# A change to a kernel

A Trainium2 kernel in Tile for eight cores. Each change is traced through the code before it is run; then its result is given, and at the end why.

## The inputs

From the reference program:

~~~python
D_MODEL = 1024
BATCH = 1
SEQ = 1024
DEPTH = 1
GRID_W = 64
CTX_LEN = 256
HEAD_DIM = 64
ATTN_HEADS = 8
ATTN_KV_HEADS = 2
GQA_GROUP = ATTN_HEADS // ATTN_KV_HEADS
RET_HEADS = 8
ATTN_WIDTH = ATTN_HEADS * HEAD_DIM
KV_WIDTH = ATTN_KV_HEADS * HEAD_DIM
RET_WIDTH = RET_HEADS * HEAD_DIM
MIX_WIDTH = ATTN_WIDTH + RET_WIDTH
IN_PROJ_WIDTH = ATTN_WIDTH + 2 * KV_WIDTH + 4 * RET_WIDTH
SPLITS = (ATTN_WIDTH, ATTN_WIDTH + KV_WIDTH, ATTN_WIDTH + 2 * KV_WIDTH,
          ATTN_WIDTH + 2 * KV_WIDTH + RET_WIDTH, ATTN_WIDTH + 2 * KV_WIDTH + 2 * RET_WIDTH,
          ATTN_WIDTH + 2 * KV_WIDTH + 3 * RET_WIDTH)
FFN_HIDDEN = -(-8 * D_MODEL // (3 * 256)) * 256
N_MOD = 6
QBLOCK = 128
RET_CHUNK = 128
ROPE_BASE = 10000.0
ATTN_SCALE = HEAD_DIM ** -0.5
EPS = 1e-6
kernel_name = 'hybrid_gqa_retention_dit_block'
_drawn_inputs = setup_float32
def setup_float32(seed: int = 0) -> dict:
    key = jax.random.key(0)
    ks = jax.random.split(key, 18)
    D = D_MODEL
    nrm = lambda k, shape: jax.random.normal(k, shape, jnp.float32)
    w = lambda k, shape, fan_in, g=1.0: nrm(k, shape) * (g * fan_in ** -0.5)
    gain = lambda k, shape: 1.0 + 0.05 * nrm(k, shape)
    gammas = 1.0 - 2.0 ** (-5.0 - jnp.arange(RET_HEADS, dtype=jnp.float32))
    base = jnp.log(-jnp.log(gammas))
    return {
        'x': nrm(ks[0], (BATCH, SEQ, D)),
        'c': nrm(ks[1], (BATCH, D)),
        'ctx': nrm(ks[2], (BATCH, CTX_LEN, D)),
        'c_ctx': nrm(ks[3], (D,)),
        'w_mod': w(ks[4], (DEPTH, D, N_MOD * D), D, 0.5),
        'b_mod': 0.02 * nrm(ks[5], (DEPTH, N_MOD * D)),
        'g_pre_mix': gain(ks[6], (DEPTH, D)),
        'g_post_mix': gain(ks[7], (DEPTH, D)),
        'g_pre_ffn': gain(ks[8], (DEPTH, D)),
        'g_post_ffn': gain(ks[9], (DEPTH, D)),
        'w_in': w(ks[10], (DEPTH, D, IN_PROJ_WIDTH), D),
        'q_norm_g': gain(ks[11], (DEPTH, HEAD_DIM)),
        'k_norm_g': gain(ks[12], (DEPTH, HEAD_DIM)),
        'ret_decay_fwd': base + 0.1 * nrm(ks[13], (DEPTH, RET_HEADS)),
        'ret_decay_bwd': base + 0.1 * nrm(ks[14], (DEPTH, RET_HEADS)),
        'w_out': w(ks[15], (DEPTH, MIX_WIDTH, D), MIX_WIDTH),
        'w_ffn_in': w(ks[16], (DEPTH, D, 2 * FFN_HIDDEN), D),
        'w_ffn_out': w(ks[17], (DEPTH, FFN_HIDDEN, D), FFN_HIDDEN),
    }
def setup_float32(seed=0):
    import zlib
    import numpy as np
    out = dict(_drawn_inputs(seed))
    spreads = {}
    factors = {'g_post_mix': 3.746,
     'g_pre_ffn': 2.991,
     'g_post_ffn': 3.8,
     'q_norm_g': 8.0,
     'k_norm_g': 8.0}
    for name, (base, spread) in spreads.items():
        noise = np.random.default_rng([zlib.crc32(name.encode()), seed]).standard_normal(out[name].shape)
        drawn = base * np.exp(spread * noise) if base else spread * noise
        out[name] = __import__('jax').numpy.asarray(drawn.astype(out[name].dtype))
    for name, factor in factors.items():
        out[name] = (out[name] * factor).astype(out[name].dtype)
    return out
def setup_inputs():
    return {k: jnp.asarray(v).astype(jnp.bfloat16) for k, v in setup_float32(0).items()}
~~~

## The kernel

This version passes the check below. Parts that the changes do not touch are left out, as marked.

~~~python
import numpy as np
import concourse.bass as bass
from concourse import mybir
from concourse.libnrt import PhysicalAddress, get_dma_mask_from_physical, logical_to_physical_core_id
BF = mybir.dt.bfloat16
H16 = mybir.dt.float16
F32 = mybir.dt.float32
ACT = mybir.ActivationFunctionType
OP = mybir.AluOpType
AX = mybir.AxisListType
ET = mybir.EngineType
EPS = 1e-6
D = 1024
HID = 2816
ALL = [list(range(8))]
DEPTH = 3
WBUFS = 17
def input_shard_spec():
    eight = ("core_a", "core_b", "hbm")
    return {
        "x": (None, eight, None),
        "c": (None, eight),
        "c_ctx": (eight,),
        "w_mod": (None, eight, None),
    }
def _tables():
# ... lines 27 to 35 left out
    posrow = np.concatenate([np.tile(p + 1, (64, 1)), np.tile(128 - p, (64, 1))], axis=0)
    posc = -np.stack([127 - p, p, 255 - p, 127 - p, p, 128 + p, p, p], axis=1)
    tab = np.concatenate([np.eye(128), np.maximum(i - j, 0), np.maximum(j - i, 0), posrow, posc], axis=1)
    return rope, tab.astype(ml_dtypes.bfloat16)
def kernel(tc, ins, outs):
    nc = tc.nc
    V, S, G, T = nc.vector, nc.scalar, nc.gpsimd, nc.tensor
# ... lines 43 to 51 left out
    ):
        n = [0]
        def sb(shape, dt, name, tag=None):
            return cp.tile(shape, dt, name=name, tag=tag or name)
        def tmp(shape, dt, tag, bufs=2):
            n[0] += 1
            return kp.tile(shape, dt, name=f"{tag}_{n[0]}", tag=tag, bufs=bufs)
        def psB(shape=(128, 512), dt=F32, hint="psB"):
            n[0] += 1
            return pp.tile(list(shape), dt, name=f"{hint}{n[0]}", tag="B", bufs=8)
        modr = sb([128, 8, 32], F32, "modr")
        modr2 = sb([128, 8, 32], F32, "modr2")
        KX = sb([65, 8, 256], H16, "KX")
        VX = sb([128, 8, 130], BF, "VX")
        KVr = sb([128, 8, 64], BF, "KVr")
        STr = sb([128, 8, 64], BF, "STr")
# ... lines 68 to 75 left out
        ):
            sems = list(cc.sems)
            def bcast(dst, src, repeat=None, rearrange=None):
                s = sems.pop(0)
                kw = dict(repeat=repeat) if repeat else dict(rearrange=rearrange)
                inc = cc.remote_dma_broadcast_einops(dst, src, remote_sem=s, **kw)
                cc.wait_inc(s, inc, acquire=[dst])
            issued = []
            def dep(d, on, why):
                tc.add_manual_dep(d.ins, on.ins.name, mybir.DependencyInfo(mybir.DependencyClass.Sync, mybir.DependencyReason.DATA), reason=why)
            def wload(dst, src, after=None):
                d = nc.sync.dma_start(out=dst, in_=src)
                if len(issued) >= DEPTH:
                    dep(d, issued[-DEPTH], "pace the weight stream")
                if after is not None:
                    dep(d, after, "behind an exchange")
                issued.append(d)
            def wtile():
                n[0] += 1
                return wp.tile([128, 2048], BF, name=f"w{n[0]}", tag="w")
            def wpiece(src, after=None):
                t = wtile()
                wload(t[:].rearrange("p (k n) -> p k n", k=src.shape[1]) if len(src.shape) == 3 else t[:], src, after)
                return t
            def wblock(src, c0, after=None):
                return [wpiece(src[:, 4 * h:4 * h + 4, c0:c0 + 512], after if h == 0 else None) for h in range(2)]
# ... lines 102 to 115 left out
            tab = sb([128, 520], BF, "tab")
            S.dma_start(out=tab[:], in_=tab_d[:, :])
            dec = sb([128, 18], BF, "dec")
# ... lines 119 to 122 left out
            ropet = sb([128, 128], F32, "ropet")
            G.dma_start(out=ropet[:], in_=rope_d[bass.ds(pid * 128, 128), :])
            G.dma_start(out=dec[:, 16:17], in_=ins["ret_decay_fwd"][0, bass.ds(pid, 1)].partition_broadcast(128))
            G.dma_start(out=dec[:, 17:18], in_=ins["ret_decay_bwd"][0, bass.ds(pid, 1)].partition_broadcast(128))
            KC = sb([65, 2, 256], H16, "KC")
            vpay = sb([128, 2, 65], BF, "vpay")
            VC = sb([128, 2, 2, 65], BF, "VC")
            V.memset(KX[64:65], 1.0)
            V.memset(KC[64:65], 1.0)
            V.memset(vpay[:, :, 64:65], 1.0)
            V.memset(VC[:, :, :, 64:65], 1.0)
            epst = sb([128, 1], F32, "epst")
# ... lines 135 to 137 left out
            ln8 = sb([128, 1], F32, "ln8")
            V.memset(ln8[:], float(np.log(0.125)))
            ident = tab[:, 0:128]
            identh = sb([128, 128], H16, "identh")
            def warm(ps, count):
                w = ps.shape[-1] if len(ps.shape) == 2 else None
                for _ in range(count):
                    T.matmul(ps[:, 0:512], ident, tab[:, 0:512], start=True, stop=True, skip_group_check=True)
            def rstd(ss, width):
                r = tmp([128, width], F32, f"rstd{width}", bufs=4)
                m = tmp([128, width], F32, f"ms{width}", bufs=4)
                S.activation(m[:], ss, ACT.Ln, bias=epst[:])
                S.activation(r[:], m[:], ACT.Exp, scale=-0.5)
                return r
            def sumsq(src, s):
                junk = tmp([128, D], BF, "junk", bufs=1)
                S.activation(junk[:, 0:src.shape[-1]], src, ACT.Square, scale=1.0 / 32, accum_out=s)
# ... lines 155 to 158 left out
            V.reciprocal(ce[:], ce[:])
            V.tensor_tensor(csil[:], ce[:], ccol[:], OP.mult)
            V.tensor_copy(identh[:], ident)
            psm = psB([128, 16, 2])
            for b in range(16):
                T.matmul(psm[:, b, :], wm1[:, b * 128:(b + 1) * 128], csil[:], start=(b == 0), stop=True, skip_group_check=True)
            mod1 = sb([128, 32], F32, "mod1")
# ... lines 166 to 170 left out
            nc.sync.dma_start(out=gqk[:, 64:128], in_=ins["k_norm_g"][0].partition_broadcast(128))
            nc.sync.dma_start(out=gqk[:, 0:64], in_=ins["q_norm_g"][0].partition_broadcast(128))
            w_qa = wblock(win, 0)
            ct = sb([128, 2, D], BF, "ct", tag="s4a")
            wload(ct[:], ins["ctx"][0].rearrange("(t p) d -> p t d", p=128))
            def xhat(src):
                s = tmp([128, 1], F32, "ss", bufs=4)
                sumsq(src, s[:])
                r = rstd(s[:], 1)
                xh = tmp([128, D], H16, "xh", bufs=3)
                V.tensor_scalar(xh[:], src, r[:], None, OP.mult)
                return xh
            def transposes(xh):
                pt = psB([128, 8, 128], H16)
                for k in range(8):
                    T.transpose(pt[:, k, :], xh[:, k * 128:(k + 1) * 128], identh[:])
                return pt
            chT = sb([128, 8, 2, 128], H16, "chT")
            xh = xhat(xt[:])
            vT = sb([128, 80], F32, "vT")
            ptv = psB([128, 80], BF)
            T.transpose(ptv[:], vecs[0:80, :], tab[0:80, 0:80])
            S.activation(vT[:], ptv[:], ACT.Copy)
            ptx = [psB([128, 4, 128], H16) for _ in range(2)]
            for k in range(8):
                T.transpose(ptx[k // 4][:, k % 4, :], xh[:, k * 128:(k + 1) * 128], identh[:])
            m1 = sb([128, 2, 8, 2], F32, "m1")
# ... lines 198 to 200 left out
            Am = sb([128, 8, 2], F32, "Am")
            V.scalar_tensor_tensor(Am[:], m1[:, 1], 1.0, vT[:, 48:56].unsqueeze(2).to_broadcast([128, 8, 2]), OP.add, OP.mult)
            hT = sb([128, 8, 128], H16, "hT", tag="s2b")
            hcT = sb([128, 8, 256], H16, "hcT", tag="s4c")
            for k in range(8):
                if k < 4:
                    V.tensor_scalar(hT[:, k, :], ptx[0][:, k, :], Am[:, k, 0:1], m1[:, 0, k, 0:1], OP.mult, OP.add)
                else:
                    S.activation(hT[:, k, :], ptx[1][:, k - 4, :], ACT.Identity, scale=Am[:, k, 0:1], bias=m1[:, 0, k, 0:1])
            lg = sb([128, 18], F32, "lg")
            S.activation(lg[:, 0:16], dec[:, 0:16], ACT.Exp)
            lgcol = sb([128, 8], F32, "lgcol")
            A1 = sb([128, 8, 128], F32, "A1", tag="s4b")
            A2 = sb([128, 8, 128], F32, "A2", tag="s4a")
            D1 = sb([128, 8, 128], F32, "D1", tag="hid")
            b3 = lambda ap, m: ap.unsqueeze(m).to_broadcast([128, 8, 128])
            G.tensor_copy(lgcol[0:64, :], lg[0:64, 0:8])
            G.tensor_copy(lgcol[64:128, :], lg[64:128, 8:16])
            G.tensor_tensor(A1[:], b3(tab[:, 128:256], 1), b3(lg[:, 0:8], 2), OP.mult)
            Cq, Sq, Ck, Sk = (sb([128, 64], H16, f"rt{i}") for i in range(4))
            def rope_tab(Ct, St, o):
                V.tensor_tensor(Ct[:], ropet[:, 0:64], gqk[:, o:o + 64], OP.mult)
                V.tensor_tensor(St[:, 0:32], ropet[:, 64:96], gqk[:, o + 32:o + 64], OP.mult)
                V.tensor_tensor(St[:, 32:64], ropet[:, 96:128], gqk[:, o:o + 32], OP.mult)
            crs = []
            def ctx_stat(t):
                s = tmp([128, 1], F32, "ss", bufs=4)
                sumsq(ct[:, t, :], s[:])
                crs.append(rstd(s[:], 1))
            def ctx_hat(t):
                xh = tmp([128, D], H16, "xh", bufs=3)
                V.tensor_scalar(xh[:], ct[:, t, :], crs[t][:], None, OP.mult)
                ch.append(xh)
# ... lines 234 to 236 left out
            rope_tab(Cq, Sq, 0)
            gkh = sb([128, 64], H16, "gkh")
            G.tensor_copy(gkh[:], gqk[:, 64:128])
            posc = sb([128, 8], F32, "posc")
            G.tensor_copy(posc[:], tab[:, 512:520])
            ropeb = sb([128, 2, 128], BF, "ropeb")
            G.tensor_copy(ropeb[:, 0, :], ropet[:])
            G.tensor_scalar(ropeb[:, 1, :], ropet[:], 0.125, None, OP.mult)
            def proj(w, ncol, lhs=None, pre=0):
                ps = psB([128, 512], hint="proj")
                warm(ps, pre)
                for k in range(8):
                    if len(w) == 2:
                        r = w[k // 4][:, (k % 4) * 512:(k % 4) * 512 + 512]
                    else:
                        r = w[0][:, k * 256:(k + 1) * 256]
                    T.matmul(ps[:, 0:ncol], hT[:, k, :] if lhs is None else lhs(k), r, start=(k == 0), stop=(k == 7))
                return ps
            def heads(ap):
                return ap.rearrange("p (h e) -> p h e", e=64)
            def squares(ps, H):
                sq = tmp([128, H, 64], F32, f"sq{H}", bufs=1 if H > 2 else 3)
                S.activation(sq[:], ps, ACT.Square, scale=0.125)
                return sq
            def head_ss(sq, H):
                ss = tmp([128, H], F32, f"ssh{H}", bufs=4)
                V.tensor_reduce(ss[:], sq[:], AX.X, OP.add)
                return ss
            def rope(dst, src, Ct, St, H, dt, tag, E=V):
                t1 = tmp([128, H, 64], dt, f"{tag}1", bufs=1)
                t2 = tmp([128, H, 64], dt, f"{tag}2", bufs=1)
                E.tensor_tensor(t1[:], src, Ct.unsqueeze(1).to_broadcast([128, H, 64]), OP.mult)
                for h in range(2):
                    E.tensor_tensor(t2[:, :, 32 * h:32 * h + 32], src[:, :, 32 - 32 * h:64 - 32 * h],
                                    St[:, 32 * h:32 * h + 32].unsqueeze(1).to_broadcast([128, H, 32]), OP.mult)
                E.tensor_tensor(dst, t1[:], t2[:], OP.add)
# ... lines 273 to 280 left out
            rope(krope[:], kraw[:], Ck[:], Sk[:], 2, H16, "rk")
            kn = tmp([128, 2, 64], H16, "kn")
            g_k = V.tensor_tensor(kn[:], krope[:], r[:].unsqueeze(2).to_broadcast([128, 2, 64]), OP.mult)
            pq = proj(w_qa, 512)
            sqq = squares(heads(pq[:]), 8)
            qraw = tmp([128, 8, 64], H16, "qraw", bufs=1)
            S.activation(qraw[:], heads(pq[:]), ACT.Copy)
# ... lines 288 to 291 left out
            V.tensor_copy(kpay[:], pt[:].rearrange("p a b -> p (a b)"))
            bcast(KX[0:64], kpay[:], repeat="R p f -> S p R f")
            bcast(VX[:], vpay[:].rearrange("p a b -> p (a b)"), repeat="R p f -> S p R f")
            w_kr = wblock(win, 1280)
            w_vr = wblock(win, 1792, g_k)
            w_own = sb([128, 8, 128], BF, "w_own")
            G.dma_start(out=w_own[:, :, 0:64], in_=win[:, :, bass.ds(pid * 64 + 1280, 64)])
            G.dma_start(out=w_own[:, :, 64:128], in_=win[:, :, bass.ds(pid * 64 + 1792, 64)])
            G.tensor_tensor(A2[:], b3(tab[:, 256:384], 1), b3(lg[:, 8:16], 2), OP.mult)
            G.tensor_tensor(A1[:], A1[:], A2[:], OP.add)
            G.tensor_tensor(D1[:], b3(tab[:, 384:512], 1), b3(lgcol[:], 2), OP.mult)
            w_gr = wblock(win, 2304)
            w_qr = wblock(win, 768)
            wm2 = [wpiece(wmod[:, 2048 * (1 + i):2048 * (2 + i)]) for i in range(2)]
            w_o = [wblock(wo, 512 * b) for b in range(2)]
            ssq = head_ss(sqq, 8)
            rq = rstd(ssq[:], 8)
            for t in range(2):
                ctx_stat(t)
            qrope = tmp([128, 8, 64], H16, "qrope", bufs=1)
            rope(qrope[:], qraw[:], Cq[:], Sq[:], 8, H16, "rq")
            qn = tmp([128, 8, 64], H16, "qn", bufs=1)
            V.tensor_tensor(qn[:], qrope[:], rq[:].unsqueeze(2).to_broadcast([128, 8, 64]), OP.mult)
            def context_h(ks, E):
                for k in ks:
                    src = chT[:, k].rearrange("p t q -> p (t q)")
                    if E is S:
                        S.activation(hcT[:, k, :], src, ACT.Identity, scale=Am[:, k, 1:2], bias=m1[:, 0, k, 1:2])
                    else:
                        E.tensor_scalar(hcT[:, k, :], src, Am[:, k, 1:2], m1[:, 0, k, 1:2], OP.mult, OP.add)
            dcT = sb([128, 8, 128], BF, "dcT")
            mask = sb([128, 8, 128], BF, "mask")
            def spin(count):
                warm(psB(hint="wm"), count)
            krr = sb([128, 8, 64], BF, "krr")
            kd = sb([128, 8, 2, 64], BF, "kd", tag="s2c")
            wk = sb([128, 8, 2], F32, "wk")
            vr = sb([128, 8, 64], BF, "vr")
            krw = tmp([128, 8, 64], BF, "krw", bufs=1)
            def ret_k():
                pkr = proj(w_kr, 512)
                S.activation(krw[:], heads(pkr[:]), ACT.Copy)
                rope(krr[:], krw[:], ropeb[:, 1, 0:64], ropeb[:, 1, 64:128], 8, BF, "rr", E=G)
                for d in range(2):
                    S.activation(wk[:, :, d], lg[:, 8 * d:8 * d + 8], ACT.Exp, scale=posc[:, d:d + 1])
                for d in range(2):
                    G.tensor_tensor(kd[:, :, d, :], krr[:], wk[:, :, d:d + 1].to_broadcast([128, 8, 64]), OP.mult)
            vrw = tmp([128, 8, 64], BF, "vrw", bufs=1)
            vsum = tmp([128, 8], F32, "vsum", bufs=1)
            QT = sb([65, 8, 128], H16, "QT")
            for hf in range(2):
                pt = psB([64, 4, 128], H16)
                for h in range(4):
                    T.transpose(pt[:, h, :], qn[:, 4 * hf + h, :], identh[:])
                if hf == 0:
                    V.tensor_copy(QT[0:64, 0:4], pt[:])
                else:
                    S.activation(QT[0:64, 4:8], pt[:], ACT.Copy)
            for t in range(2):
                ctx_hat(t)
            def ctx_T(t):
                ptc = transposes(ch[t])
                S.activation(chT[:, :, t, :], ptc[:], ACT.Copy)
            E1 = tmp([128, 8, 128], BF, "xh", bufs=3)
            def masks():
                S.activation(E1[:], A1[:], ACT.Exp, scale=-1.0)
                S.activation(dcT[:], D1[:], ACT.Exp, scale=-1.0)
                G.tensor_tensor(mask[:], E1[:], ident.unsqueeze(1).to_broadcast([128, 8, 128]), OP.add)
            def ret_v():
                pvr = proj(w_vr, 512)
                S.activation(vrw[:], heads(pvr[:]), ACT.Copy)
            def ret_vc():
                V.tensor_reduce(vsum[:], vrw[:], AX.X, OP.add)
                V.tensor_scalar(vsum[:], vsum[:], 1.0 / 64, None, OP.mult)
                G.tensor_tensor(vr[:], vrw[:], vsum[:].unsqueeze(2).to_broadcast([128, 8, 64]), OP.subtract)
# ... lines 367 to 369 left out
            def score_x(h, bs=(0, 1)):
                for b in bs:
                    ps = psB(hint="S")
                    T.matmul(ps[:], QT[0:64, h, :], KXv[0:64, 4 * b:4 * b + 4, h // 4, :], start=True, stop=True)
                    V.tensor_reduce(mx3[:, h, b:b + 1], ps[:], AX.X, OP.max)
            def score_c(h2):
                ps = psB([128, 2, 256], hint="SC")
                for u in range(2):
                    h = 2 * h2 + u
                    T.matmul(ps[:, u, :], QT[0:64, h, :], KC[0:64, h // 4, :], start=(u == 0), stop=True, skip_group_check=True)
                V.tensor_reduce(mx3[:, 2 * h2:2 * h2 + 2, 2], ps[:], AX.X, OP.max)
            def row_max(kv):
                hs = slice(4 * kv, 4 * kv + 4)
                mm = tmp([128, 4], F32, "mm")
                V.tensor_reduce(mm[:], mx3[:, hs, :], AX.X, OP.max)
                V.tensor_scalar(mxn[:, hs], mm[:], -1.0, None, OP.mult)
            def max_row(kv):
                hs = slice(4 * kv, 4 * kv + 4)
                pm = psB([128, 4, 128], hint="pm")
                for u in range(4):
                    T.matmul(pm[64:65, u, :], mxn[:, 4 * kv + u:4 * kv + u + 1], identh[:], start=(u == 0), stop=True, skip_group_check=True)
                S.activation(QT[64:65, hs, :], pm[64:65], ACT.Copy)
            mixT = sb([128, 8, 128], BF, "mixT")
            att = sb([128, 8, 64], BF, "att")
            def attend(kv, fill):
                hs = slice(4 * kv, 4 * kv + 4)
                po = psB([128, 4, 65], hint="po")
                pts = {}
                for kt in range(12):
                    if kt < 10:
                        ps = psB([128, 512], hint="ST")
                        kl = KC[:, kv, kt * 128:(kt + 1) * 128] if kt < 2 else KXv[:, kt - 2, kv, :]
                        T.matmul(ps[:], kl, QT[:, hs, :], start=True, stop=True)
                        PT = tmp([128, 4, 128], BF, "PT", bufs=4)
                        S.activation(PT[:], ps[:].rearrange("p (h q) -> p h q", h=4), ACT.Exp)
                        pts[kt] = PT
                    for f in fill.get(kt, ()):
                        f()
                    if kt > 1:
                        j = kt - 2
                        vv = VC[:, j, kv, :] if j < 2 else VX[:, j - 2, 65 * kv:65 * kv + 65]
                        for u in range(4):
                            T.matmul(po[:, u, :], pts[j][:, u, :], vv, start=(j == 0 and u == 0), stop=(j == 9), skip_group_check=True)
                return po
            def att_norm(kv, po):
                hs = slice(4 * kv, 4 * kv + 4)
                rs = tmp([128, 4, 1], F32, "rs")
                V.reciprocal(rs[:], po[:, :, 64:65])
                V.tensor_tensor(att[:, hs, :], po[:, :, 0:64], rs[:].to_broadcast([128, 4, 64]), OP.mult)
            def att_T(kv):
                pt = psB([128, 2, 128], BF)
                for j in range(2):
                    T.transpose(pt[:, j, :], att[:, 4 * kv + 2 * j:4 * kv + 2 * j + 2, :].rearrange("p a b -> p (a b)"), ident)
                S.activation(mixT[:, 2 * kv:2 * kv + 2, :], pt[:], ACT.Copy)
            knc = []
            def ctx_kv(t):
                pc = proj(w_kv, 256, lambda k, t=t: hcT[:, k, t * 128:(t + 1) * 128])
                sq = squares(heads(pc[:, 0:128]), 2)
                S.activation(VC[:, t, :, 0:64], heads(pc[:, 128:256]), ACT.Copy)
                ss = head_ss(sq, 2)
                cps[t] = (pc, rstd(ss[:], 2))
            cps = {}
            def ctx_kn(t):
                pc, r = cps[t]
                kc1 = tmp([128, 2, 64], H16, "kc1")
                V.tensor_tensor(kc1[:], heads(pc[:, 0:128]), r[:].unsqueeze(2).to_broadcast([128, 2, 64]), OP.mult)
                k2 = tmp([128, 2, 64], H16, "knc")
                V.tensor_tensor(k2[:], kc1[:], gkh[:].unsqueeze(1).to_broadcast([128, 2, 64]), OP.mult)
                knc.append(k2)
            def ctx_kT(t):
                pt = psB([64, 2, 128], H16)
                for h in range(2):
                    T.transpose(pt[:, h, :], knc[t][:, h, :], identh[:])
                S.activation(KC[0:64, :, t * 128:(t + 1) * 128], pt[:], ACT.Copy)
            kdc = sb([128, 2, 2, 64], BF, "kdc")
            vrc = sb([128, 2, 64], BF, "vrc")
            vcs = sb([128, 2], F32, "vcs")
            stf = sb([128, 8, 64], F32, "stf", tag="s2e")
            stb = sb([128, 8, 64], BF, "stb")
            wc = sb([128, 2, 2], F32, "wc")
            gam = sb([128, 1], F32, "gam")
            def own_tables():
                S.activation(lg[:, 16:18], dec[:, 16:18], ACT.Exp)
                for d in range(2):
                    S.activation(gam[64 * d:64 * d + 64, :], lg[64 * d:64 * d + 64, 16 + d:17 + d], ACT.Exp, scale=-128.0)
                    for t in range(2):
                        S.activation(wc[:, d, t:t + 1], lg[:, 16 + d:17 + d], ACT.Exp, scale=posc[:, 2 + 2 * d + t:3 + 2 * d + t], bias=ln8[:])
            def own_proj(t):
                po = psB([128, 128])
                for k in range(8):
                    T.matmul(po[:], hcT[:, k, t * 128:(t + 1) * 128], w_own[:, k, :], start=(k == 0), stop=(k == 7))
                for d in range(2):
                    S.activation(kdc[:, t, d, :], po[:, 0:64], ACT.Copy, scale=wc[:, d, t:t + 1])
                ops_[t] = po
            ops_ = {}
            def own_v(t):
                po = ops_[t]
                V.tensor_reduce(vcs[:, t:t + 1], po[:, 64:128], AX.X, OP.add)
                V.tensor_scalar(vcs[:, t:t + 1], vcs[:, t:t + 1], 1.0 / 64, None, OP.mult)
                V.tensor_scalar(vrc[:, t, :], po[:, 64:128], vcs[:, t:t + 1], None, OP.subtract)
            def own_state():
                st0 = psB([128, 64])
                for t in range(2):
                    T.matmul(st0[:], kdc[:, t].rearrange("p a b -> p (a b)"), vrc[:, t, :], start=(t == 0), stop=(t == 1))
                S.activation(stf[0:64, 0, :], st0[0:64, :], ACT.Copy)
                S.activation(stf[64:128, 0, :], st0[64:128, :], ACT.Copy)
            def send_kv():
                pkv = psB([128, 8, 64])
                for h in range(8):
                    T.matmul(pkv[:, h, :], kd[:, h].rearrange("p a b -> p (a b)"), vr[:, h, :], start=(h == 0), stop=True, skip_group_check=True)
                kvs = sb([128, 8, 64], BF, "kvs")
                S.activation(kvs[:], pkv[:], ACT.Copy)
                bcast(KVr[:], kvs[:], rearrange="R p S f -> S p R f")
            KVs = sb([128, 8, 64], BF, "KVs")
            def order_kv():
                G.tensor_copy(KVs[0:64], KVr[0:64])
                G.tensor_copy(KVs[64:128], KVr[64:128, ::-1, :])
            def scan():
                for c in range(7):
                    V.scalar_tensor_tensor(stf[:, c + 1, :], stf[:, c, :], gam[:], KVs[:, c, :], OP.mult, OP.add)
                V.tensor_copy(stb[0:64], stf[0:64])
                V.tensor_copy(stb[64:128], stf[64:128, ::-1, :])
                bcast(STr[:], stb[:], rearrange="R p S f -> S p R f")
# ... lines 493 to 497 left out
            inn = sb([128, 2, 4, 128], BF, "inn")
            mod2 = sb([128, 32], F32, "mod2")
            gs = sb([128, 512], F32, "gs")
            def ret_q():
                pqr = proj(w_qr, 512)
                qrw = tmp([128, 8, 64], BF, "krw", bufs=1)
                S.activation(qrw[:], heads(pqr[:]), ACT.Copy)
                rope(qrr[:], qrw[:], ropeb[:, 0, 0:64], ropeb[:, 0, 64:128], 8, BF, "rr", E=G)
                G.tensor_copy(qq[:], qrr[:].unsqueeze(2).to_broadcast([128, 8, 2, 64]))
            def mod_2():
                psm = psB([128, 32])
                for b in range(32):
                    T.matmul(psm[:, b:b + 1], wm2[b // 16][:, (b % 16) * 128:(b % 16) * 128 + 128], csil[:, 0:1], start=(b == 0), stop=True, skip_group_check=True)
                S.activation(mod2[:], psm[:], ACT.Copy)
                bcast(modr2[:], mod2[:], repeat="R p f -> S p R f")
            th = tmp([128, 512], F32, "sl")
            gp = []
            def gate_p():
                pg = proj(w_gr, 512)
                gp.append(pg)
                V.tensor_scalar(th[:], pg[:], -80.0, None, OP.max)
            def gate_s():
                S.activation(th[:], th[:], ACT.Exp, scale=-1.0)
                S.activation(th[:], th[:], ACT.Ln, bias=onet[:])
                S.activation(th[:], th[:], ACT.Exp, scale=-1.0)
            def gate_m():
                V.tensor_tensor(gs[:], th[:], gp[0][:], OP.mult)
            def ret_kT():
                pt = psB([128, 4, 128], BF)
                for j in range(4):
                    T.transpose(pt[:, j, :], krr[:, 2 * j:2 * j + 2, :].rearrange("p a b -> p (a b)"), ident)
                S.activation(kT[:], pt[:], ACT.Copy)
            def ret_qT():
                pt = psB([128, 8, 128], BF)
                for h in range(8):
                    T.transpose(pt[:, h, :], qq[:, h].rearrange("p a b -> p (a b)"), ident)
                V.tensor_copy(qT[:], pt[:])
                V.tensor_tensor(qdT[:], qT[:], dcT[:], OP.mult)
            def inner(par):
                pi = psB([128, 4, 128])
                rows = slice(64 * par, 64 * par + 64)
                for j in range(4):
                    T.matmul(pi[:, j, :], kT[rows, j, :], qT[rows, 2 * j + par, :], start=(j == 0), stop=True, skip_group_check=True)
                V.tensor_tensor(inn[:, par], pi[:], mask[:].rearrange("p (j t) q -> p t j q", t=2)[:, par], OP.mult)
# ... lines 542 to 558 left out
            def grow_ev(g, r):
                t = sb([128, D], BF, f"Grow{g}")
                for b in range(2):
                    V.tensor_copy(t[:, 512 * b:512 * b + 512], r[b][:])
                Grow.append(t)
            def grow(g):
                grow_ev(g, grow_mm(g))
            Grow = []
            prs = {}
            def ret_out():
                pr = psB([128, 8, 64])
                prs[0] = pr
                for h in range(8):
                    T.matmul(pr[:, h, :], inn[:, h % 2, h // 2, :], vr[:, h, :], start=(h == 0), stop=False, skip_group_check=True)
                for h in range(8):
                    T.matmul(pr[:, h, :], qdT[:, h, :], STr[:, h, :], start=False, stop=True, skip_group_check=True)
                prs[1] = squares(pr[:], 8)
            score_x(0)
            score_x(1)
            score_x(2)
            ret_k()
            score_x(3)
            ctx_T(0)
            ctx_T(1)
            own_tables()
            context_h((0, 1, 2, 3), V)
            context_h((4, 5, 6, 7), S)
            score_x(4)
            ret_v()
            masks()
            ctx_kv(0)
            score_x(5, (0,))
            ret_vc()
            ctx_kn(0)
            ctx_kv(1)
            score_x(5, (1,))
            ctx_kn(1)
            own_proj(0)
            own_proj(1)
            score_x(6)
            ctx_kT(0)
            ctx_kT(1)
            send_kv()
            score_c(0)
            score_c(1)
            row_max(0)
            gate_p()
            own_v(0)
            max_row(0)
            score_x(7)
            score_c(2)
            score_c(3)
            own_v(1)
            row_max(1)
            gate_s()
            gate_m()
            ret_q()
            po0 = attend(0, {2: [own_state, order_kv, scan], 3: [lambda: max_row(1)], 5: [ret_kT], 7: [mod_2]})
            att_norm(0, po0)
            po1 = attend(1, {1: [mod_2sum], 2: [ret_qT], 3: [lambda: att_T(0)], 4: [lambda: inner(0)], 5: [lambda: inner(1)], 6: [lambda: grow(0)]})
            ret_out()
            att_norm(1, po1)
            att_T(1)
# ... lines 622 to 628 left out
            def out_half(half, b):
                for k4 in range(4):
                    T.matmul(pm[b][:], mixT[:, 4 * half + k4, :], w_o[b][half][:, 512 * k4:512 * k4 + 512],
                             start=(half == 0 and k4 == 0), stop=(half == 1 and k4 == 3))
# ... lines 633 to 642 left out
            def rstd_pair(srcs):
                p = tmp([128, 2], F32, "pair")
                sumsq(srcs[0], p[:, 0:1])
                sumsq(srcs[1], p[:, 1:2])
                e = tmp([128, 1], F32, "paire")
                V.tensor_scalar(e[:], p[:, 0:1], EPS, None, OP.add)
                m = tmp([128, 1], F32, "ms1", bufs=4)
                r = tmp([128, 1], F32, "rstd1", bufs=4)
                S.activation(m[:], p[:, 1:2], ACT.Ln, bias=e[:])
                S.activation(r[:], m[:], ACT.Exp, scale=-0.5)
                return r
# ... lines 654 to 680 left out
            hid = sb([128, 22, 128], BF, "hid")
# ... lines 682 to 698 left out
                V.tensor_tensor(hid[:, 4 * j:4 * j + nt, :], sl[:], pab[1][:], OP.mult)
            S.preload_act_table_set("natural_log_exp_and_others")
            py = [psB(hint="y") for _ in range(2)]
            for j in range(11):
                w2 = wpiece(wf[:, 2 * j:2 * j + 2, :])
                for u in range(2):
                    k = 2 * j + u
                    for b in range(2):
                        T.matmul(py[b][:], hid[:, k, :], w2[:, 1024 * u + 512 * b:1024 * u + 512 * b + 512],
                                 start=(k == 0), stop=(k == 21))
            r = rstd_pair([py[0][:], py[1][:]])
            for b in range(2):
                V.tensor_tensor(nres[:, hv[b]], py[b][:], Grow[1][:, hv[b]], OP.mult)
            yo = sb([128, D], BF, "yo", tag="s2b")
# ... lines 713 to 732 left out
~~~

## The check

Each version is built for the chip and then run in the instruction-level simulator with its race detector on. The run must end, and the outputs must be finite and agree with the reference within bounds. A version can fail by a data race, a semaphore race, a deadlock, NaN or inf, wrong values, a read of memory that it has not written, or a refusal by the build. The simulator fills memory that was never written with NaN and refuses most reads of bytes that still belong to an earlier tile. Tile gives a tile its slot at its first write; tiles of one tag take their slots in the order in which the code first writes them, while other ready work may be reordered; a deadlock over slots is found when the kernel is built. The race detector takes semaphore waits and drains, with what follows from them, as order. Queue order serves between TensorE's matmuls and transposes, except in the row-tile case below; on another engine it does not order a compute instruction's write after an earlier compute instruction's read, whatever the distance. It also counts as data races, when nothing orders them, two engines on one PSUM bank and 32-partition quadrant, reads included; two matmuls from different row tiles of one tiling mode into one bank and quadrant; and two Pool instructions in which different Q7 cores both read or both write the same 16 partitions, the cores being counted from each operand's start partition. A wait on an engine's compute instruction covers its earlier compute instructions. Most reads of SBUF or PSUM bytes last written under another tensor's name are refused, padding included.

## Change 1, to the kernel above

~~~diff
--- before.py
+++ after.py
@@ -14,7 +14,7 @@
 HID = 2816
 ALL = [list(range(8))]
 DEPTH = 3
-WBUFS = 17
+WBUFS = 18
 def input_shard_spec():
     eight = ("core_a", "core_b", "hbm")
     return {
@@ -61,7 +61,7 @@
             return pp.tile(list(shape), dt, name=f"{hint}{n[0]}", tag="B", bufs=8)
         modr = sb([128, 8, 32], F32, "modr")
         modr2 = sb([128, 8, 32], F32, "modr2")
-        KX = sb([65, 8, 256], H16, "KX")
+        KX = sb([128, 8, 256], H16, "KX")
         VX = sb([128, 8, 130], BF, "VX")
         KVr = sb([128, 8, 64], BF, "KVr")
         STr = sb([128, 8, 64], BF, "STr")
@@ -124,11 +124,15 @@
             G.dma_start(out=ropet[:], in_=rope_d[bass.ds(pid * 128, 128), :])
             G.dma_start(out=dec[:, 16:17], in_=ins["ret_decay_fwd"][0, bass.ds(pid, 1)].partition_broadcast(128))
             G.dma_start(out=dec[:, 17:18], in_=ins["ret_decay_bwd"][0, bass.ds(pid, 1)].partition_broadcast(128))
-            KC = sb([65, 2, 256], H16, "KC")
+            KC = sb([128, 2, 256], H16, "KC")
+            QT = sb([128, 8, 128], H16, "QT")
             vpay = sb([128, 2, 65], BF, "vpay")
             VC = sb([128, 2, 2, 65], BF, "VC")
-            V.memset(KX[64:65], 1.0)
-            V.memset(KC[64:65], 1.0)
+            one2 = float(np.array([1, 1], np.float16).view(np.float32)[0])
+            def f32v(ap):
+                return ap.rearrange("p a b -> p (a b)").bitcast(F32)
+            V.memset(f32v(KX[64:128]), 0.0)
+            V.memset(f32v(KX[64:65]), one2)
             V.memset(vpay[:, :, 64:65], 1.0)
             V.memset(VC[:, :, :, 64:65], 1.0)
             epst = sb([128, 1], F32, "epst")
@@ -159,6 +163,9 @@
             V.reciprocal(ce[:], ce[:])
             V.tensor_tensor(csil[:], ce[:], ccol[:], OP.mult)
             V.tensor_copy(identh[:], ident)
+            V.memset(f32v(QT[64:128]), 0.0)
+            V.memset(f32v(KC[64:128]), 0.0)
+            V.memset(f32v(KC[64:65]), one2)
             psm = psB([128, 16, 2])
             for b in range(16):
                 T.matmul(psm[:, b, :], wm1[:, b * 128:(b + 1) * 128], csil[:], start=(b == 0), stop=True, skip_group_check=True)
@@ -171,8 +178,7 @@
             nc.sync.dma_start(out=gqk[:, 64:128], in_=ins["k_norm_g"][0].partition_broadcast(128))
             nc.sync.dma_start(out=gqk[:, 0:64], in_=ins["q_norm_g"][0].partition_broadcast(128))
             w_qa = wblock(win, 0)
-            ct = sb([128, 2, D], BF, "ct", tag="s4a")
-            wload(ct[:], ins["ctx"][0].rearrange("(t p) d -> p t d", p=128))
+            w_kr = wblock(win, 1280)
             def xhat(src):
                 s = tmp([128, 1], F32, "ss", bufs=4)
                 sumsq(src, s[:])
@@ -185,12 +191,34 @@
                 for k in range(8):
                     T.transpose(pt[:, k, :], xh[:, k * 128:(k + 1) * 128], identh[:])
                 return pt
-            chT = sb([128, 8, 2, 128], H16, "chT")
             xh = xhat(xt[:])
             vT = sb([128, 80], F32, "vT")
             ptv = psB([128, 80], BF)
             T.transpose(ptv[:], vecs[0:80, :], tab[0:80, 0:80])
             S.activation(vT[:], ptv[:], ACT.Copy)
+            lg = sb([128, 18], F32, "lg")
+            lgcol = sb([128, 8], F32, "lgcol")
+            wk = sb([128, 8, 2], F32, "wk")
+            wc = sb([128, 2, 2], F32, "wc")
+            gam = sb([128, 1], F32, "gam")
+            A1 = sb([128, 8, 128], F32, "A1", tag="s4b")
+            A2 = sb([128, 8, 128], F32, "A2", tag="s4a")
+            D1 = sb([128, 8, 128], F32, "D1", tag="hid")
+            posc = sb([128, 8], F32, "posc")
+            ropeb = sb([128, 2, 128], BF, "ropeb")
+            b3 = lambda ap, m: ap.unsqueeze(m).to_broadcast([128, 8, 128])
+            G.tensor_copy(posc[:], tab[:, 512:520])
+            G.tensor_copy(ropeb[:, 0, :], ropet[:])
+            G.tensor_scalar(ropeb[:, 1, :], ropet[:], 0.125, None, OP.mult)
+            S.activation(lg[:], dec[:], ACT.Exp)
+            for d in range(2):
+                S.activation(gam[64 * d:64 * d + 64, :], lg[64 * d:64 * d + 64, 16 + d:17 + d], ACT.Exp, scale=-128.0)
+            for d in range(2):
+                S.activation(wk[:, :, d], lg[:, 8 * d:8 * d + 8], ACT.Exp, scale=posc[:, d:d + 1])
+            G.tensor_tensor(A1[:], b3(tab[:, 128:256], 1), b3(lg[:, 0:8], 2), OP.mult)
+            G.tensor_tensor(A2[:], b3(tab[:, 256:384], 1), b3(lg[:, 8:16], 2), OP.mult)
+            G.tensor_copy(lgcol[0:64, :], lg[0:64, 0:8])
+            G.tensor_copy(lgcol[64:128, :], lg[64:128, 8:16])
             ptx = [psB([128, 4, 128], H16) for _ in range(2)]
             for k in range(8):
                 T.transpose(ptx[k // 4][:, k % 4, :], xh[:, k * 128:(k + 1) * 128], identh[:])
@@ -207,16 +235,6 @@
                     V.tensor_scalar(hT[:, k, :], ptx[0][:, k, :], Am[:, k, 0:1], m1[:, 0, k, 0:1], OP.mult, OP.add)
                 else:
                     S.activation(hT[:, k, :], ptx[1][:, k - 4, :], ACT.Identity, scale=Am[:, k, 0:1], bias=m1[:, 0, k, 0:1])
-            lg = sb([128, 18], F32, "lg")
-            S.activation(lg[:, 0:16], dec[:, 0:16], ACT.Exp)
-            lgcol = sb([128, 8], F32, "lgcol")
-            A1 = sb([128, 8, 128], F32, "A1", tag="s4b")
-            A2 = sb([128, 8, 128], F32, "A2", tag="s4a")
-            D1 = sb([128, 8, 128], F32, "D1", tag="hid")
-            b3 = lambda ap, m: ap.unsqueeze(m).to_broadcast([128, 8, 128])
-            G.tensor_copy(lgcol[0:64, :], lg[0:64, 0:8])
-            G.tensor_copy(lgcol[64:128, :], lg[64:128, 8:16])
-            G.tensor_tensor(A1[:], b3(tab[:, 128:256], 1), b3(lg[:, 0:8], 2), OP.mult)
             Cq, Sq, Ck, Sk = (sb([128, 64], H16, f"rt{i}") for i in range(4))
             def rope_tab(Ct, St, o):
                 V.tensor_tensor(Ct[:], ropet[:, 0:64], gqk[:, o:o + 64], OP.mult)
@@ -237,11 +255,9 @@
             rope_tab(Cq, Sq, 0)
             gkh = sb([128, 64], H16, "gkh")
             G.tensor_copy(gkh[:], gqk[:, 64:128])
-            posc = sb([128, 8], F32, "posc")
-            G.tensor_copy(posc[:], tab[:, 512:520])
-            ropeb = sb([128, 2, 128], BF, "ropeb")
-            G.tensor_copy(ropeb[:, 0, :], ropet[:])
-            G.tensor_scalar(ropeb[:, 1, :], ropet[:], 0.125, None, OP.mult)
+            G.tensor_tensor(A1[:], A1[:], A2[:], OP.add)
+            ct = sb([128, 2, D], BF, "ct", tag="s4a")
+            wload(ct[:], ins["ctx"][0].rearrange("(t p) d -> p t d", p=128))
             def proj(w, ncol, lhs=None, pre=0):
                 ps = psB([128, 512], hint="proj")
                 warm(ps, pre)
@@ -281,6 +297,9 @@
             rope(krope[:], kraw[:], Ck[:], Sk[:], 2, H16, "rk")
             kn = tmp([128, 2, 64], H16, "kn")
             g_k = V.tensor_tensor(kn[:], krope[:], r[:].unsqueeze(2).to_broadcast([128, 2, 64]), OP.mult)
+            for d in range(2):
+                for t in range(2):
+                    S.activation(wc[:, d, t:t + 1], lg[:, 16 + d:17 + d], ACT.Exp, scale=posc[:, 2 + 2 * d + t:3 + 2 * d + t], bias=ln8[:])
             pq = proj(w_qa, 512)
             sqq = squares(heads(pq[:]), 8)
             qraw = tmp([128, 8, 64], H16, "qraw", bufs=1)
@@ -292,13 +311,10 @@
             V.tensor_copy(kpay[:], pt[:].rearrange("p a b -> p (a b)"))
             bcast(KX[0:64], kpay[:], repeat="R p f -> S p R f")
             bcast(VX[:], vpay[:].rearrange("p a b -> p (a b)"), repeat="R p f -> S p R f")
-            w_kr = wblock(win, 1280)
             w_vr = wblock(win, 1792, g_k)
             w_own = sb([128, 8, 128], BF, "w_own")
             G.dma_start(out=w_own[:, :, 0:64], in_=win[:, :, bass.ds(pid * 64 + 1280, 64)])
             G.dma_start(out=w_own[:, :, 64:128], in_=win[:, :, bass.ds(pid * 64 + 1792, 64)])
-            G.tensor_tensor(A2[:], b3(tab[:, 256:384], 1), b3(lg[:, 8:16], 2), OP.mult)
-            G.tensor_tensor(A1[:], A1[:], A2[:], OP.add)
             G.tensor_tensor(D1[:], b3(tab[:, 384:512], 1), b3(lgcol[:], 2), OP.mult)
             w_gr = wblock(win, 2304)
             w_qr = wblock(win, 768)
@@ -306,59 +322,51 @@
             w_o = [wblock(wo, 512 * b) for b in range(2)]
             ssq = head_ss(sqq, 8)
             rq = rstd(ssq[:], 8)
-            for t in range(2):
-                ctx_stat(t)
             qrope = tmp([128, 8, 64], H16, "qrope", bufs=1)
             rope(qrope[:], qraw[:], Cq[:], Sq[:], 8, H16, "rq")
             qn = tmp([128, 8, 64], H16, "qn", bufs=1)
             V.tensor_tensor(qn[:], qrope[:], rq[:].unsqueeze(2).to_broadcast([128, 8, 64]), OP.mult)
-            def context_h(ks, E):
-                for k in ks:
-                    src = chT[:, k].rearrange("p t q -> p (t q)")
-                    if E is S:
+            hcp = [None, None]
+            def ctx_T(t):
+                for k in range(8):
+                    if t == 0 and k % 4 == 0:
+                        hcp[k // 4] = psB([128, 4, 2, 128], H16)
+                    T.transpose(hcp[k // 4][:, k % 4, t, :], ch[t][:, k * 128:(k + 1) * 128], identh[:])
+            def context_h():
+                for k in (0, 4, 1, 5, 2, 6, 3, 7):
+                    src = hcp[k // 4][:, k % 4].rearrange("p t q -> p (t q)")
+                    if k >= 4:
                         S.activation(hcT[:, k, :], src, ACT.Identity, scale=Am[:, k, 1:2], bias=m1[:, 0, k, 1:2])
                     else:
-                        E.tensor_scalar(hcT[:, k, :], src, Am[:, k, 1:2], m1[:, 0, k, 1:2], OP.mult, OP.add)
+                        V.tensor_scalar(hcT[:, k, :], src, Am[:, k, 1:2], m1[:, 0, k, 1:2], OP.mult, OP.add)
             dcT = sb([128, 8, 128], BF, "dcT")
             mask = sb([128, 8, 128], BF, "mask")
             def spin(count):
                 warm(psB(hint="wm"), count)
             krr = sb([128, 8, 64], BF, "krr")
             kd = sb([128, 8, 2, 64], BF, "kd", tag="s2c")
-            wk = sb([128, 8, 2], F32, "wk")
             vr = sb([128, 8, 64], BF, "vr")
             krw = tmp([128, 8, 64], BF, "krw", bufs=1)
-            def ret_k():
-                pkr = proj(w_kr, 512)
+            def ret_k(pkr):
                 S.activation(krw[:], heads(pkr[:]), ACT.Copy)
                 rope(krr[:], krw[:], ropeb[:, 1, 0:64], ropeb[:, 1, 64:128], 8, BF, "rr", E=G)
-                for d in range(2):
-                    S.activation(wk[:, :, d], lg[:, 8 * d:8 * d + 8], ACT.Exp, scale=posc[:, d:d + 1])
                 for d in range(2):
                     G.tensor_tensor(kd[:, :, d, :], krr[:], wk[:, :, d:d + 1].to_broadcast([128, 8, 64]), OP.mult)
             vrw = tmp([128, 8, 64], BF, "vrw", bufs=1)
             vsum = tmp([128, 8], F32, "vsum", bufs=1)
-            QT = sb([65, 8, 128], H16, "QT")
+            spin(5)
+            pkr = proj(w_kr, 512)
             for hf in range(2):
                 pt = psB([64, 4, 128], H16)
                 for h in range(4):
                     T.transpose(pt[:, h, :], qn[:, 4 * hf + h, :], identh[:])
-                if hf == 0:
-                    V.tensor_copy(QT[0:64, 0:4], pt[:])
-                else:
-                    S.activation(QT[0:64, 4:8], pt[:], ACT.Copy)
-            for t in range(2):
-                ctx_hat(t)
-            def ctx_T(t):
-                ptc = transposes(ch[t])
-                S.activation(chT[:, :, t, :], ptc[:], ACT.Copy)
+                V.tensor_copy(QT[0:64, 4 * hf:4 * hf + 4], pt[:])
             E1 = tmp([128, 8, 128], BF, "xh", bufs=3)
             def masks():
                 S.activation(E1[:], A1[:], ACT.Exp, scale=-1.0)
                 S.activation(dcT[:], D1[:], ACT.Exp, scale=-1.0)
                 G.tensor_tensor(mask[:], E1[:], ident.unsqueeze(1).to_broadcast([128, 8, 128]), OP.add)
-            def ret_v():
-                pvr = proj(w_vr, 512)
+            def ret_v(pvr):
                 S.activation(vrw[:], heads(pvr[:]), ACT.Copy)
             def ret_vc():
                 V.tensor_reduce(vsum[:], vrw[:], AX.X, OP.add)
@@ -370,13 +378,13 @@
             def score_x(h, bs=(0, 1)):
                 for b in bs:
                     ps = psB(hint="S")
-                    T.matmul(ps[:], QT[0:64, h, :], KXv[0:64, 4 * b:4 * b + 4, h // 4, :], start=True, stop=True)
+                    T.matmul(ps[:], QT[:, h, :], KXv[:, 4 * b:4 * b + 4, h // 4, :], start=True, stop=True)
                     V.tensor_reduce(mx3[:, h, b:b + 1], ps[:], AX.X, OP.max)
             def score_c(h2):
                 ps = psB([128, 2, 256], hint="SC")
                 for u in range(2):
                     h = 2 * h2 + u
-                    T.matmul(ps[:, u, :], QT[0:64, h, :], KC[0:64, h // 4, :], start=(u == 0), stop=True, skip_group_check=True)
+                    T.matmul(ps[:, u, :], QT[:, h, :], KC[:, h // 4, :], start=(u == 0), stop=True, skip_group_check=True)
                 V.tensor_reduce(mx3[:, 2 * h2:2 * h2 + 2, 2], ps[:], AX.X, OP.max)
             def row_max(kv):
                 hs = slice(4 * kv, 4 * kv + 4)
@@ -446,14 +454,6 @@
             vcs = sb([128, 2], F32, "vcs")
             stf = sb([128, 8, 64], F32, "stf", tag="s2e")
             stb = sb([128, 8, 64], BF, "stb")
-            wc = sb([128, 2, 2], F32, "wc")
-            gam = sb([128, 1], F32, "gam")
-            def own_tables():
-                S.activation(lg[:, 16:18], dec[:, 16:18], ACT.Exp)
-                for d in range(2):
-                    S.activation(gam[64 * d:64 * d + 64, :], lg[64 * d:64 * d + 64, 16 + d:17 + d], ACT.Exp, scale=-128.0)
-                    for t in range(2):
-                        S.activation(wc[:, d, t:t + 1], lg[:, 16 + d:17 + d], ACT.Exp, scale=posc[:, 2 + 2 * d + t:3 + 2 * d + t], bias=ln8[:])
             def own_proj(t):
                 po = psB([128, 128])
                 for k in range(8):
@@ -498,8 +498,7 @@
             inn = sb([128, 2, 4, 128], BF, "inn")
             mod2 = sb([128, 32], F32, "mod2")
             gs = sb([128, 512], F32, "gs")
-            def ret_q():
-                pqr = proj(w_qr, 512)
+            def ret_q(pqr):
                 qrw = tmp([128, 8, 64], BF, "krw", bufs=1)
                 S.activation(qrw[:], heads(pqr[:]), ACT.Copy)
                 rope(qrr[:], qrw[:], ropeb[:, 0, 0:64], ropeb[:, 0, 64:128], 8, BF, "rr", E=G)
@@ -512,8 +511,7 @@
                 bcast(modr2[:], mod2[:], repeat="R p f -> S p R f")
             th = tmp([128, 512], F32, "sl")
             gp = []
-            def gate_p():
-                pg = proj(w_gr, 512)
+            def gate_p(pg):
                 gp.append(pg)
                 V.tensor_scalar(th[:], pg[:], -80.0, None, OP.max)
             def gate_s():
@@ -573,49 +571,67 @@
                 for h in range(8):
                     T.matmul(pr[:, h, :], qdT[:, h, :], STr[:, h, :], start=False, stop=True, skip_group_check=True)
                 prs[1] = squares(pr[:], 8)
-            score_x(0)
-            score_x(1)
-            score_x(2)
-            ret_k()
-            score_x(3)
+            def steps(w, done):
+                box = []
+                def step(k):
+                    if k == 0:
+                        box.append(psB(hint="proj"))
+                    T.matmul(box[0][:], hT[:, k, :], w[k // 4][:, (k % 4) * 512:(k % 4) * 512 + 512], start=(k == 0), stop=(k == 7))
+                    if k == 7:
+                        done(box[0])
+                return [lambda k=k: step(k) for k in range(8)]
+            def run(*fs):
+                for f in fs:
+                    f()
+            def sx(h, b):
+                return lambda: score_x(h, (b,))
+            ctx_stat(0)
+            run(sx(0, 0), sx(0, 1))
+            ret_k(pkr)
+            ctx_stat(1)
+            run(sx(1, 0))
+            ctx_hat(0)
+            run(sx(1, 1))
+            ctx_hat(1)
+            run(sx(2, 0))
             ctx_T(0)
+            run(sx(2, 1))
             ctx_T(1)
-            own_tables()
-            context_h((0, 1, 2, 3), V)
-            context_h((4, 5, 6, 7), S)
-            score_x(4)
-            ret_v()
+            run(sx(3, 0))
+            context_h()
+            sv = steps(w_vr, ret_v)
+            run(*sv[0:4])
+            run(sx(3, 1))
+            run(*sv[4:8])
+            ctx_kv(0)
+            run(sx(4, 0))
+            ret_vc()
+            ctx_kv(1)
+            ctx_kn(0)
+            own_proj(0)
+            run(sx(4, 1))
+            ctx_kn(1)
+            own_proj(1)
             masks()
-            ctx_kv(0)
-            score_x(5, (0,))
-            ret_vc()
-            ctx_kn(0)
-            ctx_kv(1)
-            score_x(5, (1,))
-            ctx_kn(1)
-            own_proj(0)
-            own_proj(1)
-            score_x(6)
+            sg = steps(w_gr, gate_p)
+            run(*sg[0:2])
             ctx_kT(0)
+            run(sx(5, 0))
             ctx_kT(1)
-            send_kv()
+            run(*sg[2:5])
             score_c(0)
             score_c(1)
             row_max(0)
-            gate_p()
-            own_v(0)
+            run(*sg[5:8])
+            send_kv()
             max_row(0)
-            score_x(7)
-            score_c(2)
-            score_c(3)
-            own_v(1)
-            row_max(1)
-            gate_s()
-            gate_m()
-            ret_q()
-            po0 = attend(0, {2: [own_state, order_kv, scan], 3: [lambda: max_row(1)], 5: [ret_kT], 7: [mod_2]})
+            sq_ = steps(w_qr, ret_q)
+            run(*sq_[0:4])
+            po0 = attend(0, {0: sq_[4:6] + [sx(5, 1)], 1: sq_[6:8] + [sx(6, 0)], 2: [sx(6, 1)], 3: [sx(7, 0)], 4: [sx(7, 1)],
+                             5: [lambda: score_c(2)], 6: [lambda: score_c(3), lambda: row_max(1)],
+                             7: [lambda: own_v(0), lambda: own_v(1), mod_2], 8: [lambda: max_row(1)], 9: [own_state, order_kv, scan]})
             att_norm(0, po0)
-            po1 = attend(1, {1: [mod_2sum], 2: [ret_qT], 3: [lambda: att_T(0)], 4: [lambda: inner(0)], 5: [lambda: inner(1)], 6: [lambda: grow(0)]})
+            po1 = attend(1, {1: [ret_kT], 2: [gate_s], 3: [lambda: att_T(0), gate_m], 4: [ret_qT], 6: [lambda: inner(0)], 7: [lambda: inner(1), mod_2sum], 8: [lambda: grow(0)]})
             ret_out()
             att_norm(1, po1)
             att_T(1)
@@ -699,13 +715,21 @@
                 V.tensor_tensor(hid[:, 4 * j:4 * j + nt, :], sl[:], pab[1][:], OP.mult)
             S.preload_act_table_set("natural_log_exp_and_others")
             py = [psB(hint="y") for _ in range(2)]
+            last = []
             for j in range(11):
                 w2 = wpiece(wf[:, 2 * j:2 * j + 2, :])
+                if j >= 9:
+                    last.append(w2)
+                    continue
                 for u in range(2):
                     k = 2 * j + u
                     for b in range(2):
                         T.matmul(py[b][:], hid[:, k, :], w2[:, 1024 * u + 512 * b:1024 * u + 512 * b + 512],
                                  start=(k == 0), stop=(k == 21))
+            for b in range(2):
+                for k in range(18, 22):
+                    T.matmul(py[b][:], hid[:, k, :], last[k // 2 - 9][:, 1024 * (k % 2) + 512 * b:1024 * (k % 2) + 512 * b + 512],
+                             start=False, stop=(k == 21))
             r = rstd_pair([py[0][:], py[1][:]])
             for b in range(2):
                 V.tensor_tensor(nres[:, hv[b]], py[b][:], Grow[1][:, hv[b]], OP.mult)
~~~

### Trace

1. The hunks, in order.
 - `WBUFS` 17→18: pool tag "w", 18 slots.
 - `KX` 65→128 partitions.
 - `KC` 65→128; `QT` created early at 128 rows; F32-view memsets of KX rows 64:128 and row 64.
 - Memsets of QT and KC rows 64:128, then KC row 64.
 - ct load removed here; `w_kr` loaded here.
 - chT removed; lg, lgcol, wk, wc, gam, A1, A2, D1, posc, ropeb and their G and S work moved up. Tags s4a, s4b, hid.
 - Old copies of most of those removed (two hunks); `A1+=A2` and then the ct load (s4a) placed after gkh.
 - wc activations placed after g_k.
 - w_kr, A2 and A1+=A2 removed from behind the exchange.
 - ctx_T/context_h now use PSUM tiles `hcp`; ret_k and ret_v take a finished bank; spin(5) and pkr come before the QT transposes.
 - Scores contract over 128 rows.
 - own_tables removed; ret_q and gate_p take a bank.
 - New schedule with `steps`, `sx`, and new fill lists.
 - FFN tail: pieces 9 and 10 are consumed b-major.

2. SBUF space. "w" grows by one [128, 2048] BF tile, 4096 bytes per partition. chT, [128,8,2,128] H16, was 8·2·128·2 = 4096 bytes and is gone. KX, KC and QT grow only in partitions, which the allocator reserves anyway. The net is 0 bytes.

3. Legality and value of the memsets. `f32v(KX[64:128])` is [64, 8·256] H16 seen as [64, 1024] F32. QT gives [64, 512] and KC [64, 256]. Whole 4-byte words start at partition 64 on VectorE. `one2` has bits 0x3C003C00, about 0.0078, exact in fp32, so each word holds two fp16 ones. KX row 64 and KC row 64 are thus 1.0, written after the zero memset of the same rows, an overlap Tile orders as WAW.

4. Are rows 65 to 127 ever read unwritten? `T.matmul(ps[:], QT[:, h, :], KXv[:, 4 * b:4 * b + 4, h // 4, :]` reads 128 rows. QT 64:128 is zeroed beside `V.tensor_copy(identh[:], ident)`, rows 0:64 by the two copies after `pkr`. KX 0:64 arrives by bcast, 64:128 by memset. KC 0:64 is filled by ctx_kT(0) and (1), both before score_c(0). The KXv line is left out; the old attend took `KXv[:, kt - 2, kv, :]` against QT's 65 rows, so it spanned all KX rows then. 0·0 adds nothing.

5. Does the new row 64 term corrupt the maxima? K's row 64 is 1, so a score gains QT[64, h]. For heads 0–3, sx(0..3) and score_c(0), (1) precede max_row(0), so the row is 0. Heads 4–7: sx(4), sx(5,0) come early; (5,1) at kt 0, (6,0) kt 1, (6,1) kt 2, (7,0) kt 3, (7,1) kt 4, score_c(2) kt 5, score_c(3) kt 6, row_max(1) kt 6, max_row(1) kt 8. max_row(0) writes only `QT[64:65, hs, :]` for hs 0:4. All three mx3 columns of each head are written before its row_max. The ACT write after PE reads of row 64 is a new WAR within one tile, tracked by Tile.

6. Remote writes against the wider KX. A peer broadcasts into KX[0:64]; the local memset touches 64:128 only, so the bytes are disjoint.

7. Tag s4a. First writes began with ct, then A2; now they begin with A2 (G), then ct (SP). A2's last reader is `G.tensor_tensor(A1[:], A1[:], A2[:], OP.add)`, coded before `wload(ct[:]...`. That add needs lg, tab and slot s4b, and no SP load later than ct. ct on the SP queue therefore waits for G only; G's earlier gkh needs gqk, loaded on SP before. No cycle.

8. Tag "w". If wm1 and w_kv are one piece each (their loads are left out), the count runs wm1 1, w_kv 1, w_qa 2, w_kr 2, w_vr 2, w_gr 2, w_qr 2, wm2 2, w_o 4 = 18. The FFN pieces wait for wm1 and others whose readers come early. w_vr still waits on g_k, which needs w_kv and hT, not w_vr. No cycle.

9. Tag "xh", 3 slots: first writes begin with x, ctx_hat(0), ctx_hat(1), E1. E1 takes the first's slot, whose transposes are long done. "krw" (1 slot): krw in ret_k, then qrw in ret_q, after krw's rope read. "sl": th lives until gate_m, with two slots.

10. PSUM, tag B, 8 banks. `hcp` is 4·2·128·2 = 2048 bytes, exactly one bank each. From ctx_T(0) to context_h the live set is hcp0, hcp1 and one S. Later: pc0, pc1, ops_0, ops_1, S: at most 5. In attend(0), ops_0 and ops_1 live until own_v at kt 7 and pg until gate_m in attend(1). At kt 0: ops_0, ops_1, pg, the pqr box, ST and S = 6. From kt 2 po replaces the box. attend(1) kt 3: pg, po1, ST, pt. At kt 8 grow adds two banks if grow_mm (left out) uses one per half. Always below 8, so the build finds no slot cycle.

11. Bank sharing between engines. context_h gives k<4 to V on hcp[0] and k≥4 to S on hcp[1], so the two never meet in a bank. own_proj's bank is read by S (kdc) and much later by V (own_v); Tile serializes same-bank pairs. The transposes into hcp do not accumulate: the Trainium skill's PSUM page says a 1- or 2-byte transpose overwrites, and that unit-step even runs starting on a 4-byte boundary land at their own addresses; each run here is 128 elements and starts on one.

12. `steps` leaves an accumulation open across score, context and ST matmuls. Each uses its own tile, hence its own bank, so no other `first_mm` clears its bits. k runs 0..7 once: sv 0:4, 4:8; sg 0:2, 2:5, 5:8; sq_ 0:4, 4:6, 6:8. `done` fires at k = 7.

13. Moved reads. `S.activation(lg[:], dec[:], ACT.Exp)` reads all 18 columns; 16 and 17 come from G DMAs coded earlier, 0:16 from left-out lines. posc is written before wk and wc read it; ln8 is memset earlier. send_kv follows ret_k and ret_vc; own_state (kt 9) follows own_v (kt 7); inner(0) (kt 6) follows ret_kT (1), ret_qT (4) and masks; mod_2sum (kt 7) follows mod_2 and precedes grow(0). The scan finishes before ret_out reads STr.

14. Semaphores. mod_2's bcast now precedes scan's, so `sems.pop(0)` swaps those two. Each call still owns one semaphore, and every core runs the same code, so both ends agree.

15. Pool neighbours. `lgcol[64:128]` now follows A2, whose cores are counted from partition 0, with overlapping reads of lg[64:128, 8:16]. Is that unordered? The two share no written bytes. Formerly the same copy stood directly before the full-width A1, which reads the same lg partitions by other cores, with no data dependency printed either. Tile generates the waits; whether it adds one here is not visible. This remains the residual doubt.

16. FFN tail: k 0..17 in the loop, then k 18..21 per b with `last[k // 2 - 9]` = 0,0,1,1 and column 1024·(k%2); stop at 21. Every k is summed once per b.

17. Weighing. No certain fault appears. The riskiest new access is the 128-row score read of QT and KX, closed by `V.memset(f32v(QT[64:128]), 0.0)` and `V.memset(f32v(KX[64:128]), 0.0)`. What remains is the Pool core pairing of step 15, a possible race only. The forecast is a pass.

Verdict before the run: it passes the check (chance of passing: 80 in 100).

### Result

The version passed the check.

## Why change 1 passed

A near version deadlocked:

~~~text
concourse.bass_interp.DeadlockException: Deadlock detected!
Tile A2_227 (needed by I-240, InstTensorTensor from kernel.py::221) is waiting for a slot of tag 's4a' of pool 'cst' (bufs=1); all of that tag's slots are held by ct_206.
Tile w209_1206 (needed by I-1207, InstDMACopy from kernel.py::87) is waiting for a slot of tag 'w' of pool 'wts' (bufs=18); all of that tag's slots are held by w201_1127, w202_1129, w203_1131, w204_1133, w208_1204, w30_340, w31_342, w32_348, w33_350, w34_352, w35_354, w36_356, w37_358, w38_360, w39_362, w3_193, w40_364, w41_366.
If the tiles on a line above must be live at the same time, raise bufs= for their tag or give some of them another tag.
[cut]
~~~

From that version to this one:

~~~diff
--- before.py
+++ after.py
@@ -180,6 +180,4 @@
             w_qa = wblock(win, 0)
             w_kr = wblock(win, 1280)
-            ct = sb([128, 2, D], BF, "ct", tag="s4a")
-            wload(ct[:], ins["ctx"][0].rearrange("(t p) d -> p t d", p=128))
             def xhat(src):
                 s = tmp([128, 1], F32, "ss", bufs=4)
@@ -259,4 +257,6 @@
             G.tensor_copy(gkh[:], gqk[:, 64:128])
             G.tensor_tensor(A1[:], A1[:], A2[:], OP.add)
+            ct = sb([128, 2, D], BF, "ct", tag="s4a")
+            wload(ct[:], ins["ctx"][0].rearrange("(t p) d -> p t d", p=128))
             def proj(w, ncol, lhs=None, pre=0):
                 ps = psB([128, 512], hint="proj")
~~~

The easiest place to break was tag `s4a`, which has one slot shared by `ct` and `A2`, among others. Tile gives a slot at the first write, and tiles of one tag are first written in code order; both are settled by the check. The change moves A2's first write up. This version also moves `wload(ct[:]` below `G.tensor_tensor(A1[:], A1[:], A2[:], OP.add)`, A2's last reader. A2 therefore needs nothing from `ct`, and `ct` waits for an early add.

The near version kept `ct` above `xhat`, before the moved A2. Its message matches those lines: `A2_227`, needed by I-240, waits for `s4a`, "held by ct_206". Ct's readers, `ctx_stat` and `ctx_hat`, are coded far below, after the exchange and, all but `ctx_stat(0)`, among the scores. The second line, `w209_1206` without a slot among 18, is likely a consequence.

The starting kernel also had ct, then A2, then ct's readers, and it built. What likely protected it: A2 stood after both `bcast` calls, and the readers stood before the scores. No message shows which later link closed the near cycle.

On a chip. No chip run of this version is shown, and a pass in the simulator leaves that open.

The trace in hindsight. Step 7 decided it: it set A2's last reader before the ct load and found no cycle, although step 17 named the 128-row score read as riskiest.

Step 7 has one false statement: ct "waits for G only". `wload` also calls `dep(d, issued[-DEPTH], "pace the weight stream")`, so the load is also ordered behind the weight load issued three earlier. That adds no cycle. Step 1 overstates one move: only D1's `sb` call moved up, while `G.tensor_tensor(D1[:]` stays behind the exchange.

The pass settles, in the simulator, step 15's doubt about the Pool copies of `lgcol`, and shows that the eight banks of step 10 suffice, though not its counts. Step 4 leaned on the left-out `KXv` line, step 8 on the left-out wm1 and w_kv loads, step 10 on `grow_mm`, and step 13 on left-out loads of `dec`.

To carry over. When a change moves the first write of a tile whose tag has one slot, list that tag's first writes in the new code order and check that each earlier tile's last reader can finish without the later tile or work queued behind it.
